# A change to a kernel

A Trainium2 kernel in raw Bass. Each change is traced through the code before it is run; then its result is given, and at the end why.

## The inputs

From the reference program:

~~~python
D_MODEL = 1024
BATCH = 1
SEQ = 512
DEPTH = 2
DEC_BATCH = 1
DEC_SEQ = 64
PAST_LEN = 128
CHUNK = 64
LEFT_CHUNKS = 8
BAND_PAST = LEFT_CHUNKS * CHUNK
BAND = BAND_PAST + CHUNK
N_HEADS = 16
HEAD_DIM = D_MODEL // N_HEADS
REL_CLIP = 128
N_REL = 2 * REL_CLIP + 1
CONV_WIDTH = 31
CONV_STATE = CONV_WIDTH - 1
N_GROUPS = 4
EXPERTS_PER_GROUP = 8
N_EXPERTS = N_GROUPS * EXPERTS_PER_GROUP
TOP_K_IN_GROUP = 2
D_EXPERT = D_MODEL // 4
N_MIXERS = 2
N_ATTN_LAYERS = (DEPTH + 1) // 2
N_CONV_LAYERS = DEPTH // 2
RMS_EPS = 1e-6
LN_EPS = 1e-5
KV_KEEP = min(BAND_PAST, PAST_LEN)
kernel_name = 'streaming_chunkattn_conformerconv_hmoe'
_drawn_inputs = setup_inputs
def setup_inputs(seed: int = 0) -> dict:
    key = jax.random.key(seed)
    ks = jax.random.split(key, 26)
    f32 = jnp.float32
    D = D_MODEL
    A, C, L = N_ATTN_LAYERS, N_CONV_LAYERS, DEPTH
    def nrm(k, shape, scale):
        return jax.random.normal(k, shape, f32) * scale
    return {
        'x_prompt': nrm(ks[0], (BATCH, SEQ, D), 1.0),
        'x_sample': nrm(ks[1], (DEC_BATCH, DEC_SEQ, D), 1.0),
        'cache_attn_k': nrm(ks[2], (A, DEC_BATCH, KV_KEEP, N_HEADS, HEAD_DIM), 1.0),
        'cache_attn_v': nrm(ks[3], (A, DEC_BATCH, KV_KEEP, N_HEADS, HEAD_DIM), 1.0),
        'cache_conv': nrm(ks[4], (C, DEC_BATCH, CONV_STATE, D), 0.5),
        'norm_mix': 1.0 + nrm(ks[5], (L, D), 0.05),
        'norm_ffn': 1.0 + nrm(ks[6], (L, D), 0.05),
        'norm_final': 1.0 + nrm(ks[7], (D,), 0.05),
        'w_qkv': nrm(ks[8], (A, D, 3 * D), D ** -0.5),
        'w_o': nrm(ks[9], (A, D, D), D ** -0.5),
        'rel_table': nrm(ks[10], (A, N_HEADS, N_REL), 0.5),
        'w_pw1': nrm(ks[11], (C, D, 2 * D), D ** -0.5),
        'b_pw1': nrm(ks[12], (C, 2 * D), 0.02),
        'w_dw': nrm(ks[13], (C, CONV_WIDTH, D), CONV_WIDTH ** -0.5),
        'b_dw': nrm(ks[14], (C, D), 0.02),
        'ln_g': 1.0 + nrm(ks[15], (C, D), 0.05),
        'ln_b': nrm(ks[16], (C, D), 0.02),
        'w_pw2': nrm(ks[17], (C, D, D), D ** -0.5),
        'b_pw2': nrm(ks[18], (C, D), 0.02),
        'w_group': nrm(ks[19], (L, D, N_GROUPS), D ** -0.5),
        'b_group': nrm(ks[20], (L, N_GROUPS), 0.01),
        'w_router': nrm(ks[21], (L, D, N_EXPERTS), D ** -0.5),
        'b_router': nrm(ks[22], (L, N_EXPERTS), 0.01),
        'w_gate': nrm(ks[23], (L, N_EXPERTS, D, D_EXPERT), D ** -0.5),
        'w_up': nrm(ks[24], (L, N_EXPERTS, D, D_EXPERT), D ** -0.5),
        'w_down': nrm(ks[25], (L, N_EXPERTS, D_EXPERT, D), D_EXPERT ** -0.5),
    }
def setup_inputs(seed=0):
    import zlib
    import numpy as np
    out = dict(_drawn_inputs(seed))
    spreads = {}
    factors = {'ln_b': 2.939}
    for name, (base, spread) in spreads.items():
        noise = np.random.default_rng([zlib.crc32(name.encode()), seed]).standard_normal(out[name].shape)
        drawn = base * np.exp(spread * noise) if base else spread * noise
        out[name] = __import__('jax').numpy.asarray(drawn.astype(out[name].dtype))
    for name, factor in factors.items():
        out[name] = (out[name] * factor).astype(out[name].dtype)
    return out
~~~

## The kernel

This version passes the check below. Parts that the changes do not touch are left out, as marked.

~~~python
from contextlib import ExitStack
import concourse.bass as bass
from concourse import mybir
F32 = mybir.dt.float32
I32 = mybir.dt.int32
ALU = mybir.AluOpType
ACT = mybir.ActivationFunctionType
AX = mybir.AxisListType
P = 128
ROWS64 = 64
BIG = 3.0e38
class Steps:
    def __init__(self, engine, sem):
        self.engine, self.sem, self.base, self.count = engine, sem, 0, 0
    def done(self, instruction):
        instruction.then_inc(self.sem, 1)
        self.count += 1
        self.engine.wait_ge(self.sem, self.base + self.count)
    def behind(self, instruction):
        instruction.then_inc(self.sem, 1)
        self.count += 1
        self.engine.wait_ge(self.sem, self.base + self.count - 1)
# ... lines 23 to 28 left out
def encoder(nc, x_prompt, x_sample, cache_attn_k, cache_attn_v, cache_conv,
            norm_mix, norm_ffn, norm_final, w_qkv, w_o, rel_rev,
# ... lines 31 to 33 left out
    SEQ, D = x_prompt.shape[1:]
    DEC = x_sample.shape[1]
    TOKENS = SEQ + DEC
    TILES = SEQ // P + 1
    rows = [P] * (TILES - 1) + [DEC]
    C = D // P
# ... lines 40 to 43 left out
    TAPS = w_dw.shape[1]
    STATE = TAPS - 1
    GROUPS = w_group.shape[2]
    EXPERTS = w_router.shape[2]
# ... lines 48 to 57 left out
    RC = GROUPS + EXPERTS
    assert HD == CHUNK == DEC and HEADS * HD == D and KEEP == P and C == 8 and FC == 2
    SCALE = float(HD) ** -0.5
    KCOLS = SEQ + KEEP + DEC
    WIN = 2 * P
    EXT = P - 1 + WIN
    SPAN = STATE + SEQ + STATE + DEC
    OUTS = SPAN - STATE
    COPIES = P // HEADS
    STEPS = TILES
    with ExitStack() as ctx:
        def sb(name, shape, dt=F32):
            return ctx.enter_context(nc.sbuf_tensor(name, shape, dt))
        def sem(name):
            return ctx.enter_context(nc.semaphore(name))
        psum = ctx.enter_context(nc.psum_tensor("bank", [P, 8, 512], F32))
        bank = [psum[:, i, :] for i in range(8)]
# ... lines 75 to 82 left out
        xt_flat = arena[:, TILES * D:2 * TILES * D]
        ring = sb("ring", [P, 2, 2 * 3 * C * FE])
        work = sb("work", [P, 5952])
        gain = sb("gain", [P, 2, D])
        ident = sb("ident", [P, P])
        ones = sb("ones", [P, P])
        lower = sb("lower", [P, P])
# ... lines 90 to 95 stand in the diff
        warm = sb("warm", [P, 1])
        ln_eps = sb("ln_eps", [P, 1])
        cand = sb("cand", [P, EXPERTS])
        pen = sb("pen", [P, GROUPS])
        held = sb("held", [P, 2, EXPERTS])
        hot = sb("hot", [P, 2, TILES, EXPERTS])
        picked = sb("picked", [P, TILES, EXPERTS])
        before = sb("before", [P, TILES, EXPERTS])
# ... lines 104 to 142 left out
        gate_w = sb("gate_w", [P, 2, TILES])
        soft = sb("soft", [P, 3, 3, 2])
        rank_hot = qcmp_flat[:, 0:2 * CAP].rearrange("p (k r) -> p k r", k=2)
        expert_tok = qcmp_flat[:, 2 * CAP:2 * CAP + 2 * EXPERTS].rearrange("p (k e) -> p k e", k=2)
        xn = xn_flat[:].rearrange("p (j d) -> p j d", j=TILES)
# ... lines 148 to 154 stand in the diff
        y_at = [[ring[:, 1, (TILES * k + j) * D:(TILES * k + j + 1) * D] for j in range(TILES)] for k in range(2)]
        GU_SLOTS = 3
        EARLY_PAIRS = EPAIRS - 2
        FAR_FIRST = 2 * ((4 * C * FE - TILES * D + D - 1) // D)
        def cut(flat, sizes):
            out, at = [], 0
            for n in sizes:
                out.append(flat[:, at:at + n])
                at += n
            assert at <= flat.shape[1], (at, flat.shape)
            return out
        W3 = 3 * C * P
        part = cut(ring[:, 0, :], [W3, W3] + [TOKENS + DEC, KCOLS, (TILES + 1) * P] * 2 + [2 * SEQ])
# ... lines 168 to 192 left out
        ysb = [part[7], gain[:, 1, :]]
# ... lines 194 to 216 left out
        raw = gain[:, 1, :]
        DIAGS = P * (LAST_PE - 8)
        diag_flat = sb("diag", [P, DIAGS])
        tails = [a[:, C * TOKENS:C * TOKENS + 4 * P] for a in (xn_flat, xt_flat)] + [diag_flat[:]]
        diag = [tails[k // 4][:, k % 4 * P:(k % 4 + 1) * P] for k in range(LAST_PE)]
        sq = xt_flat[:, 0:C * TOKENS].rearrange("p (c t) -> p c t", c=C)
        x_in = [sem(f"x_in{j}") for j in range(TILES)]; small_in = sem("small_in"); gain_in = sem("gain_in"); consts = sem("consts")
        rel_in = sem("rel_in"); rel_ext = sem("rel_ext"); bias_in = sem("bias_in")
        bias_masked = sem("bias_masked"); zeros_in = sem("zeros_in"); wo_in = sem("wo_in")
        rooted = sem("rooted"); normed = sem("normed")
        turned = sem("turned"); turn_ev_a = sem("turn_ev_a"); turn_ev_d = sem("turn_ev_d")
        dve_steps = sem("dve_steps"); act_steps = sem("act_steps"); pool_steps = sem("pool_steps")
        wv_in = sem("wv_in"); wa_in = [sem(f"wa_in{s}") for s in range(2)]; vc_in = [sem(f"vc_in{s}") for s in range(2)]
        q_mm = sem("q_mm"); k_mm = sem("k_mm"); small_mm = sem("small_mm"); v_mm = sem("v_mm"); v4_mm = sem("v4_mm")
        q_ev = sem("q_ev"); k_ev = sem("k_ev"); small_ev = sem("small_ev"); v_ev = sem("v_ev"); v4_ev = sem("v4_ev")
        score_mm = sem("score_mm"); score_free = sem("score_free"); maxed = sem("maxed"); exped = sem("exped")
# ... lines 233 to 239 stand in the diff
        tabbed = sem("tabbed"); tabled = sem("tabled"); x_out = sem("x_out"); gathered = [sem(f"gathered{j}") for j in range(TILES)]
        combined = sem("combined")
        class ExpertSems:
            def __init__(self, tag, slots=2):
                two = lambda n: [sem(f"{tag}_{n}{s}") for s in range(slots)]
                self.y_free = sem(f"{tag}_y_free") if slots == 1 else None
                self.x_in, self.dn_in, self.y_out = two("x_in"), two("dn_in"), two("y_out")
                self.gu_in = [sem(f"{tag}_gu_in{s}") for s in range(slots if slots == 1 else GU_SLOTS)]
                (self.xt_mm, self.xt_ev_a, self.xt_ev_d, self.gu_mm, self.silu, self.hid, self.ht_mm, self.ht_ev,
                 self.dn_mm, self.y_ev_a, self.y_ev_d) = (
                    sem(f"{tag}_{n}") for n in ("xt_mm", "xt_ev_a", "xt_ev_d", "gu_mm", "silu", "hid", "ht_mm", "ht_ev",
                                                "dn_mm", "y_ev_a", "y_ev_d"))
        base = ExpertSems("ex")
        extras = [ExpertSems(f"ov{l}", 1) for l in range(LAYERS)]
        extra_end = sem("extra_end")
        raw_in = sem("raw_in"); raw_mm = sem("raw_mm"); raw_ev = sem("raw_ev")
        wp_in = [sem(f"wp_in{s}") for s in range(2)]; w2_in = sem("w2_in")
        glu_mm = sem("glu_mm"); sig_done = sem("sig_done"); glu_done = sem("glu_done");
# ... lines 258 to 265 stand in the diff
            r = rows[j]
            wait_x(act, n, j)
            out = junk[0:r, :] if n % 2 else xn[0:r, j, :]
            steps.done(nc.scalar.activation(out, x[0:r, j, :], ACT.Square, accum_out=ss[0:r, 0, j:j + 1]))
            nc.scalar.activation(ss[0:r, 1, j:j + 1], ss[0:r, 0, j:j + 1], ACT.Sqrt, bias=eps[0:r, :],
                                 scale=1.0 / D).then_inc(rooted, 1)
        def norm_dve(dve, steps, n, j):
            r = rows[j]
            dve.wait_ge(rooted, TILES * n + j + 1)
            steps.done(nc.vector.reciprocal(ss[0:r, 2, j:j + 1], ss[0:r, 1, j:j + 1]))
            if j == 0:
                dve.wait_ge(gain_in, 16 * (n + 1))
            wait_x(dve, n, j)
            out = (xf if n % 2 else xn)[0:r, j, :]
            nc.vector.scalar_tensor_tensor(out, x[0:r, j, :], ss[0:r, 2, j:j + 1], gain[0:r, 0, :], ALU.mult,
                                           ALU.mult).then_inc(normed, 1)
# ... lines 282 to 292 stand in the diff
                                         ident[0:r, 0:r])
            mm.then_inc(turned, 1)
        def turn_copy(eng, copy, n, j, half, done):
            r, at = rows[j], TILES * n + j
            if n == 1 and j == 0:
                for s in range(2):
                    eng.wait_ge(kv_out[s], 64 * PAIRS // 2 + 16)
            eng.wait_ge(turned, at + 1)
            src = bank[TURN_BANKS[at % 2][half]][:].rearrange("p (c t) -> p c t", c=4)
            dst = xw if n % 2 else xt
            copy(dst[:, 4 * half:4 * half + 4, j * P:j * P + r], src[:, :, 0:r]).then_inc(done, 1)
        def turn_act(act, n, j):
            turn_copy(act, nc.scalar.copy, n, j, 0, turn_ev_a)
        def turn_dve(dve, n, j):
            turn_copy(dve, nc.vector.tensor_copy, n, j, 1, turn_ev_d)
        def norms_act(act, steps, n):
# ... lines 309 to 318 stand in the diff
                    combine_dve(dve, steps, n // 2 - 1, j)
                if 1 <= j <= TILES:
                    norm_dve(dve, steps, n, j - 1)
                if j >= 2 and n < 2 * LAYERS:
                    turn_dve(dve, n, j - 2)
        def wait_x(eng, n, j):
            if n == 0:
                eng.wait_ge(x_in[j], 16)
            elif n % 2:
                eng.wait_ge(proj_ev, 2 * TILES * (n // 2) + 2 * (j + 1))
# ... lines 329 to 332 left out
        def xt_tile(c, j):
            return xt[:, c, j * P:j * P + rows[j]]
        def project_pe(pe, l, act_t, w, ready):
            LAST = TILES - 1
            def half(j, h, between):
                at = 2 * TILES * l + 2 * j + h
                if 2 * j + h >= 2:
                    pe.wait_ge(proj_ev, at - 1)
                if l == j == 0:
                    nc.tensor.matmul(bank[h][:], act_t[:, C - 1, 0:P], w[:, C - 1, h * HALF:(h + 1) * HALF],
                                     start=False, stop=True).then_inc(proj_mm, 1)
                    return
                for c in range(C):
# ... lines 346 to 349 left out
                    mm = nc.tensor.matmul(bank[3 + h][0:rows[j], :], act_t[:, c, j * P:j * P + rows[j]],
                                          w[:, c, h * HALF:(h + 1) * HALF], start=c == 0, stop=c == C - 1)
                mm.then_inc(proj_mm, 1)
            def both_halves():
                pe.wait_ge(proj_ev, 2 * TILES * l + 2 * LAST - 1)
                for c in range(C):
# ... lines 356 to 361 left out
                    for h in range(2):
                        mm = nc.tensor.matmul(bank[3][h * DEC:(h + 1) * DEC, :], act_t[:, c, SEQ:TOKENS],
                                              w[:, c, h * HALF:(h + 1) * HALF], start=c == 0, stop=c == C - 1)
                        if c == C - 1:
                            mm.then_inc(proj_mm, 1)
# ... lines 367 to 378 left out
            turn_pe(pe, 2 * l + 1, LAST)
            logits_pe(pe, l, LAST)
            ranks_pe(pe, l, LAST - 1)
            table_pe(pe, l, LAST - 1)
            ranks_pe(pe, l, LAST)
# ... lines 384 to 389 stand in the diff
                src = bank[3][h * DEC:(h + 1) * DEC, :] if j == LAST else bank[h if l == j == 0 else 3 + h][0:r, :]
# ... lines 391 to 397 stand in the diff
                    r = rows[j]
                    steps.done(nc.vector.tensor_tensor(x[0:r, j, :], x[0:r, j, :], bias_row[0:r, :], ALU.add))
                add(j, 0)
# ... lines 401 to 409 stand in the diff
                    turn_dve(dve, 2 * l + 1, j - 1)
                    if j >= 3:
                        table_dve(dve, steps, l, j - 3)
                    for part in range(3):
                        choose_dve(dve, steps, l, j - 1, part)
                add(j, 1)
                norm_dve(dve, steps, 2 * l + 1, j)
# ... lines 417 to 426 left out
        def step(t):
            i = t - 1
            if i < 0:
                return None, DEC, KEEP + DEC, SEQ, SEQ
# ... lines 431 to 434 left out
        def attn_pe(pe):
            def project(n, s, k, piece):
# ... lines 437 to 468 left out
                if piece == "v4":
                    pe.wait_ge(k_ev, 2 * n + 2)
                    for c in range(C // 2):
                        for e in range(2):
                            mm = nc.tensor.matmul(bank[1][e * DEC:(e + 1) * DEC, 0:P], xt_tile(2 * c + e, TILES - 1),
# ... lines 474 to 504 left out
            def values(n, s, k, t):
# ... lines 506 to 508 left out
                if t == 0:
# ... lines 510 to 512 left out
                    for j, m in ((TILES, KEEP), (TILES - 1, DEC)):
                        for h in range(2):
                            hd = slice(h * HD, (h + 1) * HD)
                            at = 0 if j == TILES else DEC
                            mm = nc.tensor.matmul(bank[2][hd, 0:DEC], vv[s][0:m, j, hd], pt[0:m, h, at:at + DEC],
# ... lines 518 to 529 left out
            def key_rows(n, s):
                pe.wait_ge(os_ev, n + 1)
                nc.tensor.transpose(bank[2][:, 0:P], kt[s][:, SEQ - KEEP:SEQ], ident[:, :])
                nc.tensor.transpose(bank[2][0:DEC, P:2 * P], kt[s][:, SEQ:TOKENS], ident[:, :]).then_inc(krow_mm, 1)
# ... lines 534 to 576 left out
            def first_value(j):
                pe.wait_ge(turn_ev_a, j + 1)
                pe.wait_ge(turn_ev_d, j + 1)
                if j == 0:
                    pe.wait_ge(wv_in, 16)
                    pe.sem_inc(wa_in[0], 16)
                last = j == TILES - 1
# ... lines 584 to 611 left out
        def attn_act(act, steps):
            def query_copy(n, s, h):
                act.wait_ge(q_mm, 2 * n + h + 1)
                nc.scalar.activation(qt[s][:, h * HT:(h + 1) * HT], bank[h][:, 0:HT], ACT.Copy, scale=SCALE).then_inc(q_ev, 1)
            def small_copy(n, s):
                act.wait_ge(small_mm, n + 1)
                nc.scalar.copy(kt[s][:, TOKENS:KCOLS], bank[2][:, P:2 * P]).then_inc(small_ev, 1)
            def key_row_copy(n, s, k):
# ... lines 620 to 622 left out
                nc.scalar.copy(k_rows[0:DEC, s, 1, :], bank[2][0:DEC, P:2 * P]).then_inc(krow_ev, 1)
# ... lines 624 to 631 left out
            def pt_copy(n, t):
                i, q, nk, q0, k0 = step(t)
                act.wait_ge(pt_mm, n * STEPS + t + PT_LEAD + 1)
                if i is None:
                    nc.scalar.copy(pt[:, :, 0:DEC], psum[:, 5:7, 0:DEC])
                    nc.scalar.copy(pt[0:DEC, :, DEC:2 * DEC], psum[0:DEC, 5:7, DEC:2 * DEC]).then_inc(pt_ev, 1)
                else:
                    nc.scalar.copy(pt[:, :, 0:nk], psum[:, 5:7, 0:nk]).then_inc(pt_ev, 1)
# ... lines 640 to 655 left out
            act.sem_inc(pt_ev, PT_LEAD)
            act.sem_inc(pt_mm, PT_LEAD)
            act.sem_inc(last_done, FREE)
            for m in (base, *extras):
                act.sem_inc(m.xt_ev_a, FREE)
                act.sem_inc(m.y_ev_a, FREE)
# ... lines 662 to 670 left out
        def attn_dve(dve, steps):
# ... lines 672 to 679 left out
            def value4_copy(n, s, k, b=1):
                dve.wait_ge(v4_mm, 2 * (n + 1))
                dve.wait_ge(kv_out[s], 64 * k + 16)
                rows4 = vv[s][0:DEC, TILES - 1, :]
                steps.done(V.tensor_copy(rows4, bank[b][DEC:2 * DEC, 0:P]))
                V.tensor_tensor(rows4, rows4, bank[b][0:DEC, 0:P], ALU.add).then_inc(v4_ev, 1)
            def add_bias(n, t):
# ... lines 687 to 692 left out
                here = lambda at, size: bias_pairs[0:q, dyn(n, 1), :, at:at + size].rearrange("p a h m -> p (a h) m")
                if i is None:
                    V.tensor_tensor(prob[0:q, b, :, KEEP:nk], psum[0:q, 3:5, 0:DEC], here(KEEP, DEC), ALU.add)
                    V.tensor_tensor(prob[0:q, b, :, 0:KEEP], psum[0:q, 3:5, DEC:nk], here(0, KEEP),
                                    ALU.add).then_inc(score_free, 1)
                else:
                    near = min(nk, WIN)
                    far = nk - near
                    if far:
                        V.tensor_tensor(prob[0:q, b, :, 0:far], psum[0:q, 3:5, 0:far],
                                        here(0, 1).to_broadcast([q, 2, far]), ALU.add)
# ... lines 704 to 707 left out
            def normalise(n, t):
# ... lines 709 to 711 left out
                steps.done(V.reciprocal(soft[0:q, b, 2, :], soft[0:q, b, 1, :]))
                for h in range(2):
                    ins = V.tensor_scalar(prob[0:q, b, h, 0:nk], prob[0:q, b, h, 0:nk], soft[0:q, b, 2, h:h + 1], None,
                                          ALU.mult)
                ins.then_inc(probs, 1)
            def sample_copy(n):
                dve.wait_ge(os_mm, n + 1)
                V.tensor_copy(xn_flat[:, dyn(n * TOKENS + SEQ, DEC)], bank[2][:, 0:DEC]).then_inc(os_ev, 1)
# ... lines 720 to 738 left out
            dve.sem_inc(score_free, SC_LEAD)
            for begins_free in (op_ev, *(x for m in (base, *extras) for x in (m.xt_ev_d, m.y_ev_d, m.hid))):
                dve.sem_inc(begins_free, FREE)
# ... lines 742 to 758 left out
        def attn_sync(sp):
# ... lines 760 to 770 left out
            sp.dma_start(bias_rows.rearrange("(i c) h m -> (c h) i m", c=COPIES),
                         rel_sb[:, 0:EXT].unsqueeze(1).to_broadcast([P, P // COPIES, EXT])).then_inc(bias_in, 16)
# ... lines 773 to 787 left out
        def attn_pool(pool):
            def store(n, s):
# ... lines 790 to 792 left out
                for src, dst in ((k_rows[:, s, 0, :], kp_out[0, 0]), (vv[s][:, TILES - 2, :], vp_out[0, 0])):
                    pool.dma_start(heads2d(dst)[:, cols(n)], src).then_inc(kv_out[s], 16)
                for src, dst in ((k_rows[0:DEC, s, 1, :], ks_out[0, 0]), (vv[s][0:DEC, TILES - 1, :], vs_out[0, 0])):
                    pool.dma_start(heads2d(dst)[KEEP - DEC:KEEP, cols(n)], src).then_inc(kv_out[s], 16)
            pool.wait_ge(bias_in, 32)
            pool.memset(bias[0:CHUNK, :, WIN - CHUNK:WIN], -BIG).then_inc(bias_masked, 1)
            zeros = lambda a: gain[:, 1, :].unsqueeze(1).to_broadcast([P, a, D])
# ... lines 800 to 802 left out
            rest_rows = slice(PAIRS * few, SLOTS // P)
            for s in range(2):
                pool.dma_start(y_rows[:, rest_rows, s * HALF:(s + 1) * HALF],
                               zeros(SLOTS // P - PAIRS * few)[:, :, 0:HALF]).then_inc(base.y_out[s], 16)
            with pool.Fori(0, PAIRS // 2) as it:
                for s in range(2):
# ... lines 809 to 820 stand in the diff
                pe.wait_ge(proj_ev, 2 * TILES * l + 2 * (j + 1))
            elif TILES * l + j >= 1:
                pe.wait_ge(picks, TILES * l + j)
                if j >= 2:
                    pe.wait_ge(tabled, TILES * l + j - 1)
            for c in range(C):
                mm = nc.tensor.matmul(logits_at(j), xw[:, c, j * P:j * P + rows[j]], router_w[:, c, :],
                                      start=c == 0, stop=c == C - 1)
            mm.then_inc(route_mm, 1)
        def ranks_pe(pe, l, j):
            out = bank[6][:, j * EXPERTS:(j + 1) * EXPERTS]
            last = j == TILES - 1
# ... lines 833 to 838 left out
            if last:
                nc.tensor.matmul(bank[7][:, 0:EXPERTS], ones[:], before[:, j, :], start=True, stop=False)
                nc.tensor.matmul(bank[7][:, 0:EXPERTS], ones[:], picked[:, j, :], start=False, stop=True).then_inc(ranks, 1)
        def table_pe(pe, l, j):
            r, out = rows[j], bank[5][:, RC:RC + EPAIRS]
# ... lines 844 to 855 left out
        def choose_dve(dve, steps, l, j, part):
            V, do, r = nc.vector, steps.done, rows[j]
            t = lambda i: tok[0:r, i, j:j + 1]
            lg, le = logits[0:r, j, 0:GROUPS], logits[0:r, j, GROUPS:RC]
            kept, second_of, some = held[0:r, 0, :], held[0:r, 1, :], cand[0:r, :]
# ... lines 861 to 867 stand in the diff
                do(V.tensor_scalar(pen[0:r, :], few, t(1), -BIG, ALU.not_equal, ALU.mult))
                return
            grouped = lambda a: a.rearrange("p (g e) -> p g e", g=GROUPS)
            if part == 1:
                do(V.tensor_tensor(grouped(kept), grouped(le), pen[0:r, :].unsqueeze(2).to_broadcast([r, GROUPS, PER_GROUP]),
                                   ALU.add))
                do(V.tensor_reduce(t(2), kept, AX.X, ALU.max))
                do(V.scalar_tensor_tensor(some, kept, t(2), down_iota[0:r, :], ALU.is_equal, ALU.mult))
# ... lines 876 to 878 left out
            do(V.scalar_tensor_tensor(second_of, hot[0:r, 0, j, :], -BIG, kept, ALU.mult, ALU.add))
            do(V.tensor_reduce(t(4), second_of, AX.X, ALU.max))
            do(V.scalar_tensor_tensor(some, second_of, t(4), down_iota[0:r, :], ALU.is_equal, ALU.mult))
# ... lines 882 to 891 left out
        def slots_dve(dve, steps, l, j):
            V, do, r = nc.vector, steps.done, rows[j]
            do(V.tensor_scalar(expert_tok[0:r], hot[0:r, :, j, :], token_no[0:r, j:j + 1], None, ALU.mult))
            dve.wait_ge(ranked, TILES * l + j + 1)
            do(V.tensor_copy(rank_sb[:, j, :], bank[6][:, j * EXPERTS:(j + 1) * EXPERTS]))
            dve.sem_inc(placed, 1)
            do(V.tensor_tensor(at_slot[0:r, :, j, :], hot[0:r, :, j, :],
                               rank_sb[0:r, j, :].unsqueeze(1).to_broadcast([r, 2, EXPERTS]), ALU.mult))
            do(V.tensor_reduce(slot_f[0:r, :, j], at_slot[0:r, :, j, :], AX.X, ALU.add))
            V.tensor_tensor(rank_hot[0:r], r_iota[0:r, :].unsqueeze(1).to_broadcast([r, 2, CAP]),
                            slot_f[0:r, :, j].unsqueeze(2).to_broadcast([r, 2, CAP]), ALU.is_equal).then_inc(routed, 1)
        def table_dve(dve, steps, l, j):
            V, do, here = nc.vector, steps.done, bank[5][:, RC:RC + EPAIRS]
# ... lines 905 to 909 left out
            if j == TILES - 1:
                do(V.tensor_scalar(no_tok[:], held_tok[:], 0.0, float(2 * SLOTS), ALU.is_equal, ALU.mult))
                do(V.scalar_tensor_tensor(tok_at[:], held_tok[:], -1.0, no_tok[:], ALU.add, ALU.add))
                do(V.tensor_tensor(slot_at[:], slot_no[:], no_tok[:], ALU.add))
            dve.sem_inc(tabled, 1)
        def router_dve(dve, steps, l):
            V, do = nc.vector, steps.done
            def over_tiles(a):
                return a.unsqueeze(1).to_broadcast([P, TILES, EXPERTS])
# ... lines 919 to 921 left out
            do(V.tensor_tensor(qcmp, bank[7][:, 0:EXPERTS].unsqueeze(2).to_broadcast([P, EXPERTS, MAXQ]),
                               qrow[:].unsqueeze(1).to_broadcast([P, EXPERTS, MAXQ]), ALU.is_gt))
            do(V.tensor_reduce(more_tiles[:], qcmp, AX.X, ALU.add))
            do(V.tensor_tensor_scan(ends[:, 1:1 + EXPERTS], more_tiles[:], zero_e[:], 0.0, ALU.add, ALU.add))
            do(V.scalar_tensor_tensor(shift[:], ends[:, 0:EXPERTS], float(CAP), more_row[:], ALU.mult, ALU.add))
            do(V.tensor_tensor(place[:, 0, :, :], rank, over_tiles(first_row[:]), ALU.add))
            do(V.scalar_tensor_tensor(place[:, 1, :, :], rank, float(CAP), over_tiles(shift[:]), ALU.is_ge, ALU.mult))
            do(V.tensor_tensor(place[:, 0, :, :], place[:, 0, :, :], place[:, 1, :, :], ALU.add))
            do(V.tensor_tensor(at_slot[:], hot[:], place[:, 0, :, :].unsqueeze(1).to_broadcast([P, 2, TILES, EXPERTS]),
                               ALU.mult))
            do(V.tensor_reduce(slot_f[:], at_slot[:], AX.X, ALU.add))
            do(V.tensor_copy(slot[:], slot_f[:]))
            do(V.scalar_tensor_tensor(far_f[:], slot_f[:], float(EXPERTS * CAP), far_row[:, 0:2 * TILES].rearrange(
                "p (k j) -> p k j", k=2), ALU.is_lt, ALU.mult))
            do(V.tensor_tensor(far_f[:], far_f[:], slot_f[:], ALU.add))
            V.tensor_scalar(far_slot[:], far_f[:], float(-EXPERTS * CAP), None, ALU.add).then_inc(far_routed, 1)
            do(V.tensor_tensor(ocmp[:], orow[:].unsqueeze(2).to_broadcast([P, OVER, EXPERTS]),
                               ends[:, 1:1 + EXPERTS].unsqueeze(1).to_broadcast([P, OVER, EXPERTS]), ALU.is_ge))
# ... lines 940 to 946 left out
            dve.sem_inc(further_known, 1)
            far = far_row[:, 0:2 * TILES].rearrange("p (k j) -> p k j", k=2)
            for part, op in ((early_slot, ALU.is_ge), (late_slot, ALU.is_lt)):
                do(V.scalar_tensor_tensor(far_f[:], slot_f[:], float(EARLY_PAIRS * P), far, op, ALU.mult))
                do(V.tensor_tensor(part[:], far_f[:], slot_f[:], ALU.add))
            dve.sem_inc(further_known, 1)
            V.tensor_tensor(gexp[:], logits[:, :, 0:GROUPS], tok[:, 0, :].unsqueeze(2).to_broadcast([P, TILES, GROUPS]),
# ... lines 954 to 959 left out
            do(V.tensor_tensor(tok[:, 8, :], tok[:, 8, :], tok[:, 7, :], ALU.mult))
            do(V.reciprocal(gate_w[:, 0, :], tok[:, 8, :]))
            do(V.tensor_tensor(gate_w[:, 1, :], gate_w[:, 0, :], tok[:, 6, :], ALU.mult))
        def experts_pool(pool, l):
# ... lines 964 to 968 left out
                                        None, bounds_check=EXPERTS * CAP - 1,
                                        oob_is_err=False).then_inc(base.y_out[local % 2], 16)
            def far_rows(j, k):
                pool.indirect_dma_start(x_over, bass.IndirectOffsetOnAxis(far_slot[0:rows[j], k, j:j + 1], 0),
                                        xf[0:rows[j], j, :], None, bounds_check=OVER * CAP - 1, oob_is_err=False).then_inc(
# ... lines 974 to 979 stand in the diff
                rows_in(local)
            far = [(j, k) for j in range(TILES) for k in range(2)]
            pool.wait_ge(far_routed, l + 1)
            for n in range(FAR_FIRST):
                far_rows(*far[n])
# ... lines 985 to 1008 left out
        def y_rows_in(pool, j, k, part):
            pool.indirect_dma_start(y_at[k][j][0:rows[j], :], None, y_sorted,
                                    bass.IndirectOffsetOnAxis(part[0:rows[j], k, j:j + 1], 0),
# ... lines 1012 to 1020 left out
        def combine_dve(dve, steps, l, j):
            r = rows[j]
            dve.wait_ge(gathered[j], landed(j, l + 1))
            steps.done(nc.vector.scalar_tensor_tensor(x[0:r, j, :], y_at[0][j][0:r, :], gate_w[0:r, 0, j:j + 1],
                                                      x[0:r, j, :], ALU.mult, ALU.add))
            nc.vector.scalar_tensor_tensor(x[0:r, j, :], y_at[1][j][0:r, :], gate_w[0:r, 1, j:j + 1],
                                           x[0:r, j, :], ALU.mult, ALU.add).then_inc(combined, 1)
# ... lines 1028 to 1063 left out
        def ex_turn_copy(eng, copy, m, i, s, half, done):
            eng.wait_ge(m.xt_mm, i + 1)
            copy(xte[s][:, 4 * half:4 * half + 4, :], bank[half][:].rearrange("p (c r) -> p c r", c=4)).then_inc(done, 1)
# ... lines 1067 to 1070 left out
        def ex_hid_dve(dve, m, i, s):
            dve.wait_ge(m.silu, i + 1)
            nc.vector.tensor_tensor(hid, sg, bank[2 + s][:, FE:2 * FE], ALU.mult).then_inc(m.hid, 1)
# ... lines 1074 to 1076 left out
        def ex_y_copy(eng, copy, m, i, s, k, half, done):
# ... lines 1078 to 1082 left out
            copy(ysb[s][:, half * HALF:(half + 1) * HALF], bank[5 + half][:]).then_inc(done, 1)
# ... lines 1084 to 1114 left out
        def experts_act(act, l):
            ex_turn_copy(act, nc.scalar.copy, base, EPAIRS * l, 0, 0, base.xt_ev_a)
            router_act(act, l)
            def body(i, s, k, local, more):
                ex_silu_act(act, base, i, s)
                if more:
                    ex_turn_copy(act, nc.scalar.copy, base, i + 1, (s + 1) % 2, 0, base.xt_ev_a)
                ex_y_copy(act, nc.scalar.copy, base, i, s, k, 0, base.y_ev_a)
            turns(body, l)
            extra = extras[l]
            def further(i):
                ex_turn_copy(act, nc.scalar.copy, extra, i, 0, 0, extra.xt_ev_a)
                ex_silu_act(act, extra, i, 0)
                ex_y_copy(act, nc.scalar.copy, extra, i, 0, i, 0, extra.y_ev_a)
# ... lines 1129 to 1144 left out
        def gu_load(sp, l, p, which=(0, 1)):
            s = p % GU_SLOTS
            for w in which:
                src = (w_gate, w_up)[w]
                sp.dma_start(wgu[s][:, w, :, :, :].rearrange("p e c f -> p e (c f)"),
                             src[l, 2 * p:2 * p + 2].rearrange("e (p c) f -> p e (c f)", c=C)).then_inc(base.gu_in[s], 16)
# ... lines 1151 to 1153 left out
        def first_loads(sp, l, s):
# ... lines 1155 to 1159 left out
                dn_load(sp, l, s, s)
            if s == 1:
                def x_store(j):
                    sp.wait_ge(normed, TILES * (2 * l + 1) + j + 1)
                    sp.dma_start(x_rows[j * P:j * P + rows[j], :], xf[0:rows[j], j, :]).then_inc(x_out, 16)
# ... lines 1165 to 1173 stand in the diff
                dn_load(sp, l, s, s)
        def experts_sync(sp, l):
            if l == 1:
                sp.wait_ge(proj_ev, 2 * TILES * (l + 1))
                dn_load(sp, l, 1, 1)
            def loads(local):
                i = EPAIRS * l + local
                down_first = local >= GU_SLOTS
                if local + GU_SLOTS < EPAIRS and not down_first:
                    sp.wait_ge(base.gu_mm, i + 1)
                    gu_load(sp, l, local + GU_SLOTS)
# ... lines 1185 to 1187 left out
                if local + GU_SLOTS < EPAIRS and down_first:
                    gu_load(sp, l, local + GU_SLOTS)
            extra = extras[l]
            def extra_loads(o):
                sp.wait_ge(far_scattered, 16 * (2 * TILES - FAR_FIRST) * (l + 1))
                sp.dma_start(xe[0], rows_of(x_over, o)).then_inc(extra.x_in[0], 16)
                with sp.If(tiles - 2 * o < 2):
                    sp.sem_inc(extra.gu_in[0], 32)
                    sp.sem_inc(extra.dn_in[0], 16)
# ... lines 1197 to 1199 left out
            def expert_load(o, e):
                    expert = sp.value_load(over_expert[0:1, dyn(2 * o + e, 1)], min_val=0, max_val=EXPERTS - 1)
                    for w, src in enumerate((w_gate, w_up)):
                        sp.dma_start(wgu[GU_SLOTS - 1][:, w, e, :, :].rearrange("p c f -> p (c f)"),
                                     src[l, dyn(expert, 1)].rearrange("e (p c) f -> p (e c f)", c=C)).then_inc(extra.gu_in[0], 16)
                    sp.dma_start(wdn[0][:, e, :, :].rearrange("p c n -> p (c n)"),
                                 w_down[l, dyn(expert, 1)].rearrange("e (p c) n -> p (e c n)", c=FC)).then_inc(extra.dn_in[0], 16)
            def extra_store(o):
# ... lines 1208 to 1211 left out
                sp.sem_inc(extra.y_free, 1)
            sp.wait_ge(x_out, 16 * TILES * (l + 1))
            sp.wait_ge(far_first, 16 * FAR_FIRST * (l + 1))
            gu_load(sp, l, 2, (1,))
            sp.dma_start(gain[:, 0, :], broadcast(norm_mix[l + 1] if l + 1 < LAYERS else norm_final)).then_inc(gain_in, 16)
# ... lines 1217 to 1225 left out
            sp.sem_inc(extra.y_free, FREE)
# ... lines 1227 to 1234 left out
            sp.sem_inc(extra_end, 1)
# ... lines 1236 to 1268 left out
        def conv_pe(pe):
# ... lines 1270 to 1288 left out
            pe.wait_ge(turn_ev_d, TILES * 2 + HALF_TILES)
# ... lines 1290 to 1294 left out
            pe.wait_ge(turn_ev_d, TILES * 3)
# ... lines 1296 to 1332 left out
        def conv_act(act, steps):
            act.wait_ge(raw_mm, 1)
            nc.scalar.copy(chan, bank[5][:, 0:C * NV].rearrange("p (c v) -> p c v", c=C)).then_inc(raw_ev, 1)
            act.wait_ge(raw_mm, 2)
            nc.scalar.copy(state, bank[6][:, 0:C * STATE].rearrange("p (c k) -> p c k", c=C)).then_inc(raw_ev, 1)
# ... lines 1338 to 1349 left out
            def last(n, s):
                act.wait_ge(glu_done, 2 * n + 2 + GLU_LEAD)
                nc.scalar.copy(last_flat[:, dyn(2 * n * STATE, STATE)], u[s][:, SEQ:SEQ + STATE])
                nc.scalar.copy(last_flat[:, dyn((2 * n + 1) * STATE, STATE)], u[s][:, SPAN - STATE:SPAN]).then_inc(last_done, 1)
            def products(n, s, some):
                for m in some:
# ... lines 1356 to 1360 left out
                    nc.scalar.activation(out, u[s][:, m:m + OUTS], ACT.Copy, scale=cvec[s][:, m:m + 1]).then_inc(prod_done, 1)
            act.sem_inc(side_done, SIDE_LEAD)
# ... lines 1363 to 1389 left out
            nc.scalar.activation(sig[:, SEQ:TOKENS], bank[7][:, 0:DEC], ACT.Sqrt, bias=ln_eps[:]).then_inc(std_done, 1)
            for c in range(C):
                act.wait_ge(scaled, c + 1)
                nc.scalar.activation(dw[:, c, :], dw[:, c, :], ACT.Silu, bias=chan[:, c, TAPS + 2:TAPS + 3],
                                     scale=chan[:, c, TAPS + 1:TAPS + 2]).then_inc(swished, 1)
# ... lines 1395 to 1399 left out
        def conv_pool(pool):
            def chunk(n, s, more):
# ... lines 1402 to 1410 left out
                for at, end, m in ((0, SEQ, SEQ), (SEQ, OUTS, DEC)):
                    out = xn_flat[:, dyn(n * TOKENS + at, m)]
# ... lines 1413 to 1421 left out
        def conv_dve(dve, steps):
            V = nc.vector
            dve.sem_inc(conv_done, CONV_LEAD)
            dve.sem_inc(glu_done, GLU_LEAD)
            dve.sem_inc(prod_done, PROD_LEAD)
            for s in range(2):
                steps.done(V.memset(u[s][:, 0:STATE], 0.0))
            def gated(n, s, h, banks=NEXT_GLU):
# ... lines 1430 to 1434 left out
                if h == 0:
                    V.scalar_tensor_tensor(u[s][:, STATE:STATE + GT], bank[banks[0][0]][:, 0:GT], a, sig[:, 0:GT],
                                           ALU.add, ALU.mult).then_inc(glu_done, 1)
                    return
                V.scalar_tensor_tensor(u[s][:, STATE + GT:STATE + SEQ], bank[banks[1][0]][:, 0:SEQ - GT], a, sig[:, GT:SEQ], ALU.add,
                                       ALU.mult)
                V.scalar_tensor_tensor(u[s][:, SPAN - DEC:SPAN], bank[banks[1][0]][:, SEQ - GT:GT], a, sig[:, SEQ:TOKENS],
                                       ALU.add, ALU.mult).then_inc(glu_done, 1)
                dve.wait_ge(glu_done, 2 * n + 2 + GLU_LEAD)
            def taps(n, s, more):
                first = SIDE if more else LAST_DVE
                w = lambda t: cvec[s][:, t:t + 1]
                src = lambda t: u[s][:, t:t + OUTS]
                dve.wait_ge(conv_done, n + CONV_LEAD)
                steps.done(V.tensor_scalar(acc[0], src(first), w(first), cvec[s][:, TAPS:TAPS + 1], ALU.mult, ALU.add))
                steps.behind(V.tensor_scalar(acc[1], src(first + 1), w(first + 1), None, ALU.mult))
                for t in range(first + 2, TAPS - 1):
                    a = acc[(t - first) % 2]
                    steps.behind(V.scalar_tensor_tensor(a, src(t), w(t), a, ALU.mult, ALU.add))
# ... lines 1454 to 1457 left out
                outs = [(xn_flat[:, dyn(n * TOKENS + at, m)], slice(end - m, end), m)
                        for at, end, m in ((0, SEQ, SEQ), (SEQ, OUTS, DEC))]
                for out, cut_, m in outs:
                    ins = V.scalar_tensor_tensor(out, u[s][:, t + cut_.start:t + cut_.stop], w(t), a[:, cut_], ALU.mult, ALU.add)
# ... lines 1462 to 1478 left out
            for k in range(LAST_PE):
                t = LAST_SIDE + k
                ins = V.tensor_scalar(diag[k], ident[:], chan[:, C - 1, t:t + 1], None, ALU.mult)
# ... lines 1482 to 1493 left out
            for c in range(C):
                V.tensor_tensor(dw[:, c, 0:SEQ], dw[:, c, 0:SEQ], bank[0][:], ALU.subtract)
                V.tensor_tensor(dw[:, c, SEQ:TOKENS], dw[:, c, SEQ:TOKENS], bank[1][:, 0:DEC], ALU.subtract).then_inc(centred, 1)
            dve.wait_ge(std_done, 1)
            steps.done(V.reciprocal(sig[:], sig[:]))
            for c in range(C):
                V.tensor_tensor(dw[:, c, :], dw[:, c, :], sig[:], ALU.mult).then_inc(scaled, 1)
# ... lines 1501 to 1505 left out
        def _(sp):
            sp.dma_start(rel_sb[:, P - 1:P - 1 + WIN],
                         rel_rev[0, :, 0:WIN].unsqueeze(0).to_broadcast([COPIES, HEADS, WIN])).then_inc(rel_in, 16)
            for j in range(TILES):
                src = x_prompt[0, j * P:(j + 1) * P, :] if j < TILES - 1 else x_sample[0]
                sp.dma_start(x[0:rows[j], j, :], src).then_inc(x_in[j], 16)
                if j == 0:
                    sp.dma_start(gain[:, 0, :], broadcast(norm_mix[0])).then_inc(gain_in, 16)
            attn_sync(sp)
            for l in range(LAYERS):
                if l == 1:
                    conv_first(sp)
                sp.wait_ge(normed, TILES * (2 * l + 1))
# ... lines 1519 to 1524 stand in the diff
                    conv_sync(sp)
                    sp.wait_ge(conv_done, C + CONV_LEAD)
                    sp.dma_start(b2, broadcast(b_pw2[0])).then_inc(b2_in, 16)
                    sp.wait_ge(last_ev, 1)
                    sp.dma_start(cp_out[0, 0], last_rows[0:STATE, :]).then_inc(out_done, 16)
                    sp.dma_start(cs_out[0, 0], last_rows[STATE:2 * STATE, :]).then_inc(out_done, 16)
                    sp.wait_ge(out_done, 32)
# ... lines 1532 to 1535 left out
            for j in range(TILES):
                sp.wait_ge(normed, TILES * 2 * LAYERS + j + 1)
                dst = y_prompt[0, j * P:(j + 1) * P, :] if j < TILES - 1 else y_sample[0]
                sp.dma_start(dst, xn[0:rows[j], j, :]).then_inc(out_done, 16)
            sp.wait_ge(out_done, 16 * (TILES + 2))
        @block.gpsimd
        def _(pool):
# ... lines 1543 to 1545 left out
            pool.sem_inc(consts, 1)
            for t, fill, cmp, pat, mult, b in ((ident, 1.0, ALU.not_equal, [[-1, P]], 1, 0),):
                steps.done(pool.memset(t[:], 0.0))
                pool.affine_select(out=t[:], in_=t[:], compare_op=cmp, fill=fill, base=b, pattern=pat,
                                   channel_multiplier=mult).then_inc(consts, 1)
            pool.wait_ge(rel_in, 16)
            pool.tensor_copy(rel_sb[:, 0:P - 1], rel_sb[:, P - 1:P].to_broadcast([P, P - 1])).then_inc(rel_ext, 1)
# ... lines 1553 to 1556 left out
            steps.done(pool.memset(gain[:, 1, :], 0.0))
            for s in range(2):
                steps.done(pool.memset(qt[s][:, TOKENS:TOKENS + DEC], 0.0))
            steps.done(pool.memset(logits[:], 0.0))
# ... lines 1561 to 1568 left out
            steps.done(pool.tensor_scalar(first_row[:], up_i[:, 0:EXPERTS], float(CAP), None, ALU.mult))
            steps.done(pool.tensor_scalar(more_row[:], down_iota[:], -1.0, float(CAP), ALU.add, ALU.mult))
            steps.done(pool.tensor_scalar(qrow[:], orow[:, 1:1 + MAXQ], float(CAP), None, ALU.mult))
# ... lines 1572 to 1575 left out
            pool.sem_inc(consts, CONSTS - 2)
            pool.dma_start(heads2d(ks_out[0, 0])[0:KEEP - DEC, :], heads2d(cache_attn_k[0, 0])[DEC:KEEP, :]).then_inc(kv_out[0], 16)
            pool.dma_start(heads2d(vs_out[0, 0])[0:KEEP - DEC, :], heads2d(cache_attn_v[0, 0])[DEC:KEEP, :]).then_inc(kv_out[1], 16)
# ... lines 1579 to 1624 left out
_INS = ['x_prompt', 'x_sample', 'cache_attn_k', 'cache_attn_v', 'cache_conv', 'norm_mix', 'norm_ffn', 'norm_final',
# ... lines 1626 to 1650 left out
~~~

## The check

Each version is built for the chip and then run in the instruction-level simulator with its race detector on. The run must end, and the outputs must be finite and agree with the reference within bounds. A version can fail by a data race, a semaphore race, a deadlock, NaN or inf, wrong values, a read of memory that it has not written, or a refusal by the build. The simulator fills memory that was never written with NaN and refuses most reads of bytes that still belong to an earlier tile. The race detector takes semaphore waits and drains, with what follows from them, as order. Queue order serves between TensorE's matmuls and transposes, except in the row-tile case below; on another engine it does not order a compute instruction's write after an earlier compute instruction's read, whatever the distance. It also counts as data races, when nothing orders them, two engines on one PSUM bank and 32-partition quadrant, reads included; two matmuls from different row tiles of one tiling mode into one bank and quadrant; and two Pool instructions in which different Q7 cores both read or both write the same 16 partitions, the cores being counted from each operand's start partition. A wait on an engine's compute instruction covers its earlier compute instructions. Most reads of SBUF or PSUM bytes last written under another tensor's name are refused, padding included.

## Change 1, to the kernel above

~~~diff
--- before.py
+++ after.py
@@ -90,6 +90,7 @@
         mean_w = sb("mean_w", [P, P])
         router_w = sb("router_w", [P, C, RC])
         router_b = sb("router_b", [P, RC])
+        gain_pc = sb("gain_pc", [P, C])
         logits = sb("logits", [P, TILES, RC])
         ss = sb("ss", [P, 3, TILES])
         eps = sb("eps", [P, 1])
@@ -148,7 +149,7 @@
         xn_pc = xn_flat[:].rearrange("p (j q c) -> p j c q", j=TILES, c=C)
         xt = xt_flat[:, 0:C * TOKENS].rearrange("p (c t) -> p c t", c=C)
         xf = xt_flat[:].rearrange("p (j d) -> p j d", j=TILES)
-        xf_pc = xt_flat[:].rearrange("p (j q c) -> p j c q", j=TILES, c=C)
+        x_pc = x[:].rearrange("p j (q c) -> p j c q", c=C)
         xw = work[:, 0:C * TOKENS].rearrange("p (c t) -> p c t", c=C)
         junk = work[:, C * TOKENS:C * TOKENS + D]
         EARLY_TILES = 4 * C * FE // D - TILES
@@ -233,7 +234,7 @@
         probs = sem("probs"); pt_mm = sem("pt_mm"); pt_ev = sem("pt_ev"); os_mm = sem("os_mm"); os_ev = sem("os_ev")
         op_mm = sem("op_mm"); op_ev = sem("op_ev"); krow_mm = sem("krow_mm"); krow_ev = sem("krow_ev")
         kv_out = [sem(f"kv_out{s}") for s in range(2)]
-        proj_mm = sem("proj_mm"); proj_ev = sem("proj_ev")
+        router_scaled = sem("router_scaled"); last_scaled = sem("last_scaled"); proj_mm = sem("proj_mm"); proj_ev = sem("proj_ev")
         route_mm = sem("route_mm"); gates_max = sem("gates_max"); gates_exp = sem("gates_exp"); picks = sem("picks"); ranks = sem("ranks"); summed = sem("summed")
         routed = sem("routed"); ranked = sem("ranked"); placed = sem("placed"); far_routed = sem("far_routed")
         far_first = sem("far_first"); far_scattered = sem("far_scattered"); further_known = sem("further_known"); b2_in = sem("b2_in")
@@ -258,8 +259,8 @@
         u_filled = sem("u_filled"); last_done = sem("last_done"); conv_done = sem("conv_done"); prod_done = sem("prod_done"); side_done = sem("side_done")
         last_mm = sem("last_mm"); last_ev = sem("last_ev")
         mean_mm = sem("mean_mm"); centred = sem("centred"); sq_done = sem("sq_done"); var_mm = sem("var_mm")
-        var_ev = sem("var_ev"); std_done = sem("std_done"); scaled = sem("scaled"); swished = sem("swished")
-        y_ready = sem("y_ready"); out_done = sem("out_done")
+        std_done = sem("std_done"); scaled = sem("scaled"); swished = sem("swished")
+        out_done = sem("out_done")
         dyn = bass.ds
         FREE = 1
         def norm_act(act, steps, n, j):
@@ -282,11 +283,14 @@
         TURN_BANKS = ((0, 1), (2, 7))
         def turn_pe(pe, n, j):
             r, at = rows[j], TILES * n + j
-            pe.wait_ge(normed, at + 1)
+            if n % 2:
+                pe.wait_ge(proj_ev, 2 * TILES * (n // 2) + 2 * (j + 1))
+            else:
+                pe.wait_ge(normed, at + 1)
             if at >= 2:
                 pe.wait_ge(turn_ev_a, at - 1)
                 pe.wait_ge(turn_ev_d, at - 1)
-            src = xf_pc if n % 2 else xn_pc
+            src = x_pc if n % 2 else xn_pc
             for c in range(C):
                 b = bank[TURN_BANKS[at % 2][c // 4]]
                 mm = nc.tensor.transpose(b[:, (c % 4) * P:(c % 4) * P + r], src[0:r, j, c, :],
@@ -309,10 +313,16 @@
             for j in range(TILES + 1):
                 if j >= 1 and n % 2:
                     turn_act(act, n, j - 1)
+                    if j >= TILES - 1:
+                        turn_copy(act, nc.scalar.copy, n, j - 1, 1, turn_ev_d)
                 if j < TILES:
                     norm_act(act, steps, n, j)
                 if j >= 1 and n % 2 == 0 and n < 2 * LAYERS:
                     turn_act(act, n, j - 1)
+            if n % 2:
+                act.wait_ge(last_scaled, 2 * (n // 2) + 1)
+                nc.scalar.activation(xf[0:DEC, TILES - 1, :], x[0:DEC, TILES - 1, :], ACT.Copy,
+                                     scale=ss[0:DEC, 2, TILES - 1:TILES]).then_inc(last_scaled, 1)
         def norms_dve(dve, steps, n):
             for j in range(TILES + 2):
                 if n > 0 and j < TILES:
@@ -384,6 +394,9 @@
             table_pe(pe, l, LAST)
         def project_dve(dve, steps, l, bias_row):
             LAST = TILES - 1
+            dve.wait_ge(small_in, 80 * (l + 1))
+            nc.vector.tensor_tensor(router_w[:], router_w[:], gain_pc[:].unsqueeze(2).to_broadcast([P, C, RC]),
+                                    ALU.mult).then_inc(router_scaled, 1)
             def add(j, h):
                 dve.wait_ge(proj_mm, 2 * TILES * l + 2 * j + h + 1)
                 r, cols = rows[j], slice(h * HALF, (h + 1) * HALF)
@@ -391,7 +404,6 @@
                 nc.vector.tensor_tensor(x[0:r, j, cols], x[0:r, j, cols], src, ALU.add).then_inc(proj_ev, 1)
             for j in range(TILES):
                 if j == LAST:
-                    turn_dve(dve, 2 * l + 1, j - 1)
                     table_dve(dve, steps, l, j - 3)
                     slots_dve(dve, steps, l, j - 2)
                 if bias_row is not None:
@@ -401,9 +413,10 @@
                 if j == LAST:
                     add(j, 1)
                     choose_dve(dve, steps, l, j - 1, 0)
-                    norm_dve(dve, steps, 2 * l + 1, j)
                     choose_dve(dve, steps, l, j - 1, 1)
-                    turn_dve(dve, 2 * l + 1, j)
+                    dve.wait_ge(rooted, TILES * (2 * l + 1) + j + 1)
+                    steps.done(nc.vector.reciprocal(ss[0:rows[j], 2, j:j + 1], ss[0:rows[j], 1, j:j + 1]))
+                    dve.sem_inc(last_scaled, 1)
                     choose_dve(dve, steps, l, j - 1, 2)
                     continue
                 if j >= 1:
@@ -809,12 +822,13 @@
                     store(2 * it + s, s)
                     pool.dma_start(y_rows[:, dyn((2 * it + s) * few, few), :], zeros(few)).then_inc(zeros_in, 16)
         def logits_at(j):
-            return bank[4 if j >= TILES - 2 else 5][0:rows[j], 0:RC]
+            b = {TILES - 1: 3, TILES - 2: 4}.get(j, 5)
+            return bank[b][0:rows[j], 0:RC]
         def logits_pe(pe, l, j):
             pe.wait_ge(turn_ev_a, TILES * (2 * l + 1) + j + 1)
             pe.wait_ge(turn_ev_d, TILES * (2 * l + 1) + j + 1)
             if j == 0:
-                pe.wait_ge(small_in, 64 * (l + 1))
+                pe.wait_ge(router_scaled, l + 1)
             if j == TILES - 1:
                 pe.wait_ge(picks, TILES * l + j - 1)
             elif j == TILES - 2:
@@ -861,7 +875,8 @@
             few = down_iota[0:r, EXPERTS - GROUPS:EXPERTS]
             if part == 0:
                 dve.wait_ge(route_mm, TILES * l + j + 1)
-                do(V.tensor_tensor(logits[0:r, j, :], logits_at(j), router_b[0:r, :], ALU.add))
+                do(V.scalar_tensor_tensor(logits[0:r, j, :], logits_at(j), ss[0:r, 2, j:j + 1], router_b[0:r, :], ALU.mult,
+                                          ALU.add))
                 do(V.tensor_reduce(t(0), lg, AX.X, ALU.max))
                 do(V.scalar_tensor_tensor(some[:, 0:GROUPS], lg, t(0), few, ALU.is_equal, ALU.mult))
                 do(V.tensor_reduce(t(1), some[:, 0:GROUPS], AX.X, ALU.max))
@@ -974,6 +989,10 @@
                     far_first if 2 * j + k < FAR_FIRST else far_scattered, 16)
             if l == 0:
                 pool.wait_ge(zeros_in, 16 * (PAIRS + 1))
+            last = xf[0:DEC, TILES - 1, :]
+            pool.wait_ge(gain_in, 16 * (2 * l + 2))
+            pool.wait_ge(last_scaled, 2 * (l + 1))
+            pool.tensor_tensor(last, last, gain[0:DEC, 0, :], ALU.mult).then_inc(normed, 1)
             pool.wait_ge(x_out, 16 * TILES * (l + 1))
             pool.wait_ge(tabled, TILES * (l + 1))
             for local in range(2):
@@ -1165,9 +1184,8 @@
                 for j in range(TILES - 1):
                     x_store(j)
                 sp.wait_ge(proj_mm, 2 * TILES * (l + 1))
-                gu_load(sp, l, 1, (0,))
+                gu_load(sp, l, 1)
                 x_store(TILES - 1)
-                gu_load(sp, l, 1, (1,))
                 gu_load(sp, l, 2, (0,))
             if s == 0:
                 gu_load(sp, l, 0)
@@ -1519,6 +1537,7 @@
                 sp.dma_start(gain[:, 0, :], broadcast(norm_ffn[l])).then_inc(gain_in, 16)
                 for src, dst in ((w_group[l], router_w[:, :, 0:GROUPS]), (w_router[l], router_w[:, :, GROUPS:RC])):
                     sp.dma_start(dst, src.rearrange("(p c) n -> p c n", c=C)).then_inc(small_in, 16)
+                sp.dma_start(gain_pc[:], norm_ffn[l].rearrange("(p c) -> p c", c=C)).then_inc(small_in, 16)
                 for src, dst in ((b_group[l], router_b[:, 0:GROUPS]), (b_router[l], router_b[:, GROUPS:RC])):
                     sp.dma_start(dst, broadcast(src)).then_inc(small_in, 16)
                 if l == 1:
~~~

### Trace

1. Hunks in order.
- `gain_pc` [P, 8] fp32 is added (32 bytes per partition).
- `xf_pc` becomes `x_pc`, a view of `x`.
- Semaphores `router_scaled` and `last_scaled` are added; `var_ev` and `y_ready` go.
- `turn_pe`, odd n: waits `proj_ev` in place of `normed` and transposes `x`.
- `norms_act`, odd n: ACT also copies half 1 of tiles 3 and 4 (`turn_ev_d`), then writes scaled `xf` of tile 4.
- `project_dve`: scales `router_w`; drops `turn_dve` of tiles 3 and 4 and `norm_dve` of tile 4, keeping a reciprocal and a `sem_inc`.
- `logits_at`: tile 4 moves from bank 4 to bank 3. `logits_pe` j=0 waits `router_scaled`.
- `choose_dve` part 0: logits times `ss[..,2,j]` plus `router_b`.
- `experts_pool`: multiplies tile 4 by gain, increments `normed`.
- `first_loads`: both halves of `gu_load(sp, l, 1)` precede `x_store(4)`.
- SP: one more `small_in` DMA.

2. Arithmetic. TILES=5, C=8, RC=36. `x_pc` takes d = q*C + c; `router_w` and `gain_pc` use `"(p c)"` with the same meaning. The matmul gives sum of x·g·w, and `ALU.mult` by 1/rms then `ALU.add` of `router_b` restores the normed logits. The scaling runs once per layer on freshly loaded weights. The forms are equal up to fp32 rounding.

3. `small_in`: five DMAs of 16 per layer make 80; `dve.wait_ge(small_in, 80 * (l + 1))` matches, and it covers `gain_pc`, `router_w` and `router_b`. At l=1 SP waits `normed` ≥ 15 before reloading, after DVE's and PE's layer-0 uses. SP issues these DMAs before `conv_sync`, so the wait at the head of `project_dve` needs nothing from projection in the printed lines. `router_scaled` reaches l+1, and `logits_pe` j=0 waits that. Semaphore total: two in, two out.

4. Does a shared `turn_ev_d` let the wrong increment meet a wait? For n=1 DVE raises it for tiles 0..2 (to 8), ACT for tiles 3, 4 (to 10). ACT's tile-3 copy waits `turned` ≥ 9, from a transpose that waits `proj_ev` ≥ 8, which is `add(3, 1)`. DVE issues `turn_dve(2l+1, 2)` before `add(3, 1)`, so a wait on that add covers it: the 8 precedes the 9. Going into n=2, the DVE increment to 11 follows a PE transpose queued after `logits_pe(4)`, which waited for 10. n=3 repeats this at 18, 19, 20. The order of increments is fixed.

5. Does turning earlier hurt? `proj_ev` 2(j+1) is `add(j, 1)`, after bias and both halves, so `x` is complete. It is an earlier event on the same DVE path than `normed`, so it adds no PE cycle. `x` is next written by `combine_dve`, after the expert chain. The old `normed` also implied ACT's norm was done, hence earlier ACT reads of banks 2 and 7. `proj_ev` no longer gives that directly. For n=3, ACT's bank-7 `Sqrt` read feeds `std_done`, DVE's `scaled`, ACT's `swished` and then the projection input, so it is covered. For n=1, ACT's `key_row_copy` of bank 2 precedes turn 5; the `pt_ev` waits for later steps would cover it if the copy is issued before them, but the issue order is left out. The bank of the `last_mm` copies is also left out. No printed line shows a conflict.

6. ACT copies of tiles 3 and 4: tile 3 (at=8) uses banks 0, 1; tile 4 (at=9) uses 2, 7. PE's `ranks_pe(4)` into bank 7 comes after `logits_pe(4)`, which waits `turn_ev_d` 10. Readers of older `work` contents: the `kv_out` wait at j=0 and the chain through `proj_ev` cover them. Order on ACT: tile 3 turns, norm 4, tile 4 turns. `choose_dve(3, 0)` needs tile 3's logits, whose copies do not wait on DVE's tile-4 work. No cycle.

7. Bank 3 for tile 4: `both_halves` writes all of bank 3 and `add(4, 0)`, `add(4, 1)` read it. `turn_pe(4)` waits `proj_ev` 10, so both reads end before `logits_pe(4)`. In the old code tile 4 shared bank 4 with tile 3, protected by `normed`; that protection has gone, since `picks` 5l+3 counts only tiles 0..2. The move to bank 3 therefore keeps PE off the bank-4 words `choose_dve(3, 0)` reads. The experts' later uses of bank 3 as `bank[2 + s]` come after `x_in`, which needs `tabled` 5(l+1), after tile 4 was chosen.

8. The new STT has one PSUM input, one SBUF tensor and a [r,1] SBUF pointer, all from partition 0; the Trainium skill allows one PSUM tensor input on VectorE. `ss[..,2,j]` for j<4 comes from `norm_dve(j)` in the preceding iteration. For j=4 it comes from the reciprocal, waited through `steps.done`, ahead of the tile-4 choice.

9. Tile-4 norm. DVE: reciprocal, completion wait, `dve.sem_inc(last_scaled, 1)`. A sequencer increment alone would not be completion, as the PSUM page says, but the `steps.done` wait comes before it. ACT waits 2l+1, writes `xf`, makes 2l+2. Pool waits 2(l+1), and `gain_in` 16(2l+2), which is `norm_ffn[l]`. The following gain load waits `x_out`, thus `x_store(4)`, thus Pool's `normed`: no overwrite. `xf` tile 4 overlaps old `xt` and diag columns, whose PE readers are behind DVE's `proj_mm` wait for the last projection.

10. `normed` now has two writers. Pool's increment follows DVE's tile-3 norm through `last_scaled`; DVE's n=2 norms follow the combine, which needs Pool. The tenth and twentieth increments are fixed. `far_rows` reads `xf` after `x_out`. Pool reads SBUF only and its operands start at partition 0.

11. `gu_load(sp, l, 1)` moves its second half ahead of `x_store(4)`. It still follows `proj_mm` 10(l+1), covering PE's weight reads. DVE may then still read the layer-1 bias: no wait in `both_halves` reaches past `add(3, 1)`, which comes before the tile-4 bias add. If `bias_row` lay in slot 1's second half this would race, but the placement of `b2` and `wgu` is left out. SP now reaches `x_store(4)` with nothing in Pool waiting on that load, so no cycle arises.

12. Weighing: counters, banks and the tile-4 hand-off all close. The riskiest access is ACT's `turn_ev_d` increment beside DVE's, closed by `turn_dve` standing before `add(3, 1)`. What remains are the unprinted placements of steps 5 and 11, both possible data races. The forecast is a pass.

Verdict before the run: it passes the check (chance of passing: 73 in 100).

### Result

The version passed the check.

## Why change 1 passed

A near version failed with a data race:

~~~text
PsumBankConflict: PSUM bank conflict (core 0): PE WRITE(bank) and the earlier DVE READ(bank) both use PSUM bank 4, partitions 0-31, and nothing orders them: the earlier instruction is DVE instruction #386 and engine PE is only synchronized with DVE instructions through #385.
[cut]
~~~

From that version to this one:

~~~diff
--- before.py
+++ after.py
@@ -823,5 +823,6 @@
                     pool.dma_start(y_rows[:, dyn((2 * it + s) * few, few), :], zeros(few)).then_inc(zeros_in, 16)
         def logits_at(j):
-            return bank[4 if j >= TILES - 2 else 5][0:rows[j], 0:RC]
+            b = {TILES - 1: 3, TILES - 2: 4}.get(j, 5)
+            return bank[b][0:rows[j], 0:RC]
         def logits_pe(pe, l, j):
             pe.wait_ge(turn_ev_a, TILES * (2 * l + 1) + j + 1)
~~~

The riskiest place is the logits of the last tile. `choose_dve(dve, steps, l, j - 1, 0)` in the last iteration reads tile 3's logits from bank 4. The change removes two DVE events that used to hold PE back until after that read: tile 4's `normed`, which `turn_pe` awaited, and `turn_dve(dve, 2 * l + 1, j)`, which raised `turn_ev_d`. Now `turn_pe` waits `proj_ev` 10(l+1), raised by `add(j, 1)` just before that choice, and ACT makes both turn copies. `pe.wait_ge(picks, TILES * l + j - 1)` asks for 5l+3, which does not cover the choice of tile 3.

The near version kept tile 4 in bank 4 with `bank[4 if j >= TILES - 2 else 5]`. Its message puts PE's write against DVE #386, with PE synchronized only through #385: likely the choice's first instruction and `add(4, 1)`. Here `b = {TILES - 1: 3, TILES - 2: 4}.get(j, 5)` sends tile 4 to bank 3. DVE's reads of projection results there end at the `proj_ev` value that `turn_pe` awaits. The deciding rule, in the PSUM page and the message, is that two engines may not use one bank and quadrant unordered.

The trace in hindsight. The forecast was right. Step 7 decided it: it saw that the old protection was gone, that `picks` 5l+3 does not cover tile 3, and that bank 3 is free. It credits only `normed`; in the kernel before the change DVE's tile-4 `turn_dve` held PE back too. Step 12 named `turn_ev_d` as the riskiest access, whereas the near run broke at bank 4. Steps 5 and 11 left doubts on left-out lines (issue order of `key_row_copy`, the bank of the `last_mm` copies, placement of `b2` and `wgu`); the pass settles them for the simulator's race detector, not for the chip. Steps 7 and 9 also touch left-out lines (the `picks` increment, the readers of the `xt` area), which the pass likewise supports.

To carry over. When a change moves an engine's wait to an earlier event, or hands its copies to another engine, list every PSUM read that the old event had covered, and check that each such bank is either no longer shared or has another wait.
